# A change to a kernel

A Trainium2 kernel in Tile. Each change is traced through the code before it is run; then its result is given, and at the end why.

## The inputs

From the reference program:

~~~python
D_MODEL = 1024
BATCH = 1
SEQ = 1024
DEPTH = 2
MEM_LEN = 256
N_MIXERS = 4
GROUP_WIDTH = D_MODEL // N_MIXERS
HEAD_DIM = 64
GROUP_HEADS = GROUP_WIDTH // HEAD_DIM
Q_BLOCK = 128
RET_CHUNK = 128
RET_THETA = 10000.0
CONV_WIDTH = 4
LRU_C = 8.0
RWKV_W_RANK = 64
RWKV_A_RANK = 64
RWKV_V_RANK = 32
RWKV_G_RANK = 128
RWKV_GN_EPS = 64e-5
XATTN_HEADS = 4
XATTN_HEAD_DIM = D_MODEL // XATTN_HEADS
D_FF = 4 * D_MODEL
NORM_EPS = 1e-6
FOX_WIDTH = 3 * GROUP_WIDTH + GROUP_HEADS
LRU_WIDTH = 2 * GROUP_WIDTH
RWKV_WIDTH = 3 * GROUP_WIDTH + RWKV_W_RANK + RWKV_A_RANK + RWKV_G_RANK
RET_WIDTH = 4 * GROUP_WIDTH
FOX_OFF = 0
LRU_OFF = FOX_OFF + FOX_WIDTH
RWKV_OFF = LRU_OFF + LRU_WIDTH
RET_OFF = RWKV_OFF + RWKV_WIDTH
IN_WIDTH = RET_OFF + RET_WIDTH
kernel_name = 'hybrid_parallel_heads_decoder'
F32 = jnp.float32
~~~

The reference program's inputs, by name, type and shape:

~~~text
x: float32 [1, 1024, 1024]
mem: float32 [1, 256, 1024]
norm_mix_pre: float32 [2, 1024]
norm_mix_post: float32 [2, 1024]
norm_xa_pre: float32 [2, 1024]
norm_xa_post: float32 [2, 1024]
norm_mem: float32 [2, 1024]
norm_mlp_pre: float32 [2, 1024]
norm_mlp_post: float32 [2, 1024]
w_in: float32 [2, 1024, 3332]
w_out: float32 [2, 1024, 1024]
fox_f_bias: float32 [2, 4]
lru_conv_w: float32 [2, 4, 256]
lru_conv_b: float32 [2, 256]
lru_ra_w: float32 [2, 4, 64, 64]
lru_ra_b: float32 [2, 256]
lru_ri_w: float32 [2, 4, 64, 64]
lru_ri_b: float32 [2, 256]
lru_lambda: float32 [2, 256]
rwkv_mu: float32 [2, 1024]
rwkv_w0: float32 [2, 256]
rwkv_w2: float32 [2, 64, 256]
rwkv_a0: float32 [2, 256]
rwkv_a2: float32 [2, 64, 256]
rwkv_g2: float32 [2, 128, 256]
rwkv_k_k: float32 [2, 256]
rwkv_k_a: float32 [2, 256]
rwkv_r_k: float32 [2, 4, 64]
rwkv_gn_w: float32 [2, 256]
rwkv_gn_b: float32 [2, 256]
rwkv_v0: float32 [1, 256]
rwkv_v1: float32 [1, 256, 32]
rwkv_v2: float32 [1, 32, 256]
ret_gn_w: float32 [2, 256]
xa_wq: float32 [2, 1024, 1024]
xa_wk: float32 [2, 1024, 1024]
xa_wv: float32 [2, 1024, 1024]
xa_wo: float32 [2, 1024, 1024]
mlp_w1: float32 [2, 1024, 4096]
mlp_w2: float32 [2, 4096, 1024]
~~~

## The kernel

This version passes the check below. Parts that the changes do not touch are left out, as marked.

~~~python
from contextlib import ExitStack
import concourse.bass as bass
import concourse.tile as tile
from concourse import mybir
F32 = mybir.dt.float32
F32R = mybir.dt.float32r
BF16 = mybir.dt.bfloat16
AF = mybir.ActivationFunctionType
ALU = mybir.AluOpType
AX = mybir.AxisListType
PSUM = bass.MemoryType.PSUM
DRAM = bass.MemoryType.DRAM
D = 1024
S = 1024
MEM = 256
L = 2
G = 256
FF = 4096
EPS = 1e-6
GN_EPS = 64e-5
NT = S // 128
PP = {}
def _pp_layout():
    off = 0
    for name, n in (
        ("mu", 8), ("w0", 2), ("a0", 2), ("k_k", 2), ("k_a", 2), ("r_k", 2), ("v0", 2),
        ("conv_w", 8), ("conv_b", 2), ("ra_b", 2), ("ri_b", 2), ("lam", 2), ("ret_w", 2),
        ("gn_w", 4), ("gn_b", 4), ("f_b", 4),
    ):
        PP[name] = (off, n)
        off += n
    return off
NPP = _pp_layout()
class Kern:
    def __init__(self, ctx, tc, I, out):
        self.tc = tc
        self.nc = tc.nc
        self.I = I
        self.out = out
        pool = lambda name, **kw: ctx.enter_context(tc.tile_pool(name=name, **kw))
        self.cst = pool("cst", bufs=1)
        self.sm = pool("sm", bufs=2)
        self.big = pool("big", bufs=1)
        self.ps = pool("ps", bufs=1, space=PSUM)
# ... lines 45 to 49 left out
    def nm(self, s):
        self.n += 1
        return f"{s}_{self.n}"
    def open_region(self, name):
        if self.regctx is not None:
            self.regctx.close()
        self.regctx = ExitStack()
        self.reg = self.regctx.enter_context(self.tc.tile_pool(name=self.nm("reg" + name), bufs=1, reuse_waits="tile"))
    def slot(self, tag, shape=(128, 1024), dtype=F32, name="t"):
        return (self.reg if tag == "r" else self.big).tile(list(shape), dtype, name=self.nm(name), tag=tag, bufs=self.nb[tag])
    def psum(self, tag, shape=(128, 512), name="p"):
        full = self.ps.tile([128, 512], F32, name=self.nm(name), tag="ps_" + tag, bufs=self.npb[tag])
        n = 1
        for s in shape[1:]:
            n *= s
        ap = full[0:shape[0], 0:n]
        if len(shape) == 3:
            ap = ap.rearrange("p (a b) -> p a b", a=shape[1])
        elif len(shape) == 4:
            ap = ap.rearrange("p (a b c) -> p a b c", a=shape[1], b=shape[2])
        return ap
    def small(self, shape, tag, bufs=2):
        return self.sm.tile(list(shape), F32, name=self.nm(tag), tag=tag, bufs=bufs)
    def dram(self, shape, name):
        return self.dr.tile(list(shape), F32, name=self.nm(name), tag=self.nm("d" + name))
    def dma(self, out, in_):
        return self.nc.sync.dma_start(out, in_)
    def consts(self):
        nc = self.nc
        self.ident = self.cst.tile([128, 128], F32, name="ident")
        self.dma(self.ident, self.I["ident"])
        self.identb = self.cst.tile([128, 128], BF16, name="identb")
        nc.vector.tensor_copy(self.identb, self.ident)
        cm = self.slot("xs", (128, 128), name="cm")
        self.dma(cm, self.I["cmask"])
        self.cmaskb = self.cst.tile([128, 128], BF16, name="cmaskb")
        nc.vector.tensor_copy(self.cmaskb, cm)
        self.ones = self.cst.tile([128, 1], F32, name="ones")
        nc.vector.memset(self.ones, 1.0)
        self.neghalf = self.cst.tile([128, 8], F32, name="neghalf")
        nc.vector.memset(self.neghalf, -0.5)
        self.pp = self.cst.tile([128, L, NPP], F32, name="pp")
        self.dma(self.pp, self.I["pp"].rearrange("l p n -> p l n"))
        self.pd = self.cst.tile([128, L, 24], F32, name="pd")
        pp, pd = self.pp, self.pd
        def col(name):
            o, n = PP[name]
            return pp[:, :, o:o + n]
        for i, name in enumerate(("w0", "a0", "v0", "ra_b", "ri_b", "ret_w")):
            nc.vector.tensor_scalar(pd[:, :, 2 * i:2 * i + 2], col(name), 0.5, None, ALU.mult)
        nc.vector.tensor_scalar(pd[:, :, 12:14], col("k_a"), -1.0, 1.0, ALU.mult, ALU.add)
        nc.vector.tensor_scalar(pd[:, :, 16:24], col("mu"), -1.0, 1.0, ALU.mult, ALU.add)
        lam = col("lam")
        t = self.small([128, L, 2], "lam0", 1)
# ... lines 104 to 106 left out
        m = self.small([128, L, 2], "lam1", 1)
        nc.vector.tensor_scalar(m, lam, 0.0, None, ALU.min)
        nc.vector.tensor_tensor(m, m, t, ALU.subtract)
        nc.vector.tensor_scalar(pd[:, :, 14:16], m, -2.0, None, ALU.mult)
    def par(self, l, name, i, rows=slice(0, 128)):
        o, n = PP[name]
        return self.pp[rows, l, o + i:o + i + 1]
    def half(self, l, name, i):
        o = 2 * ("w0", "a0", "v0", "ra_b", "ri_b", "ret_w").index(name)
        return self.pd[:, l, o + i:o + i + 1]
    def split(self, h, lo, src):
        self.nc.scalar.copy(h, src)
        self.nc.vector.tensor_tensor(lo, src, h, ALU.subtract)
    def wunit(self, src, n=1024, tags=("wh", "wl")):
        raw = self.slot("wr", name="wraw")
        self.dma(raw[:, 0:n], src)
        h = self.slot(tags[0], dtype=F32R, name="wh")
        lo = self.slot(tags[1], dtype=F32R, name="wl")
        self.split(h[:, 0:n], lo[:, 0:n], raw[:, 0:n])
        return h, lo
    def mm3(self, ps, wh, wl, xh, xl, first, last):
        mm = self.nc.tensor.matmul
        mm(ps, wh, xl, start=first, stop=False)
        mm(ps, wh, xh, start=False, stop=False)
        mm(ps, wl, xh, start=False, stop=last)
    def mm3m(self, ps, xh, xl, wh, wl, first, last):
        mm = self.nc.tensor.matmul
        mm(ps, xl, wh, start=first, stop=False)
        mm(ps, xh, wh, start=False, stop=False)
        mm(ps, xh, wl, start=False, stop=last)
# ... lines 137 to 150 left out
    def rstd(self, ss, n, eps, k=1, ph=""):
        nc = self.nc
        t = self.small([128, max(k, 1)], "rs0" + ph, 3)
        nc.gpsimd.tensor_scalar(t[:, 0:k], ss, 1.0 / n, eps, ALU.mult, ALU.add)
        r = self.small([128, max(k, 1)], "rs1" + ph, 3)
        nc.gpsimd.tensor_tensor(r[:, 0:k], t[:, 0:k], self.neghalf[:, 0:k], ALU.pow)
        return r[:, 0:k]
    def gain(self, l, i):
        g = self.slot("g", name="gain")
        self.dma(g, self.I["gains"][l, i:i + 1, :].partition_broadcast(128))
        return g
    def new_hT(self, tag):
        r = []
        for half in range(2):
            r.append([
                tuple(self.slot(tag, (128, 2, 512), F32R, name="hT") for _ in range(2))
                for _ in range(4)
            ])
        return r
    def hT_half(self, tag):
        return [
            tuple(self.slot(tag, (128, 2, 512), F32R, name="hT") for _ in range(2))
            for _ in range(4)
        ]
    def pre_norm(self, x, g, dst, c0, pst="u"):
        nc = self.nc
        xs = self.slot("xs", name="xsn")
        ss = self.small([128, 1], "ssn", 3)
        nc.scalar.activation(xs, x, AF.Square, accum_out=ss)
        r = self.rstd(ss, D, EPS)
        nc.vector.scalar_tensor_tensor(xs, x, r, g, ALU.mult, ALU.mult)
        for b in range(2):
            pt = self.psum(pst, (128, 4, 128), "pt")
            for j in range(4):
                k = 4 * b + j
                nc.tensor.transpose(pt[:, j, :], xs[:, k * 128:(k + 1) * 128], self.ident)
            for j in range(2):
                h, lo = dst(2 * b + j)
                self.split(h[:, :, c0:c0 + 128], lo[:, :, c0:c0 + 128], pt[:, 2 * j:2 * j + 2, :])
    def post_norm(self, ya, yb, x, g):
        nc = self.nc
        ss = self.small([128, 2], "ssp", 3)
        jk = self.slot("xs", (128, 2, 512), name="junk")
        nc.scalar.activation(jk[:, 0], ya, AF.Square, accum_out=ss[:, 0:1])
        nc.scalar.activation(jk[:, 1], yb, AF.Square, accum_out=ss[:, 1:2])
        s1 = self.small([128, 1], "ssq", 3)
        nc.gpsimd.tensor_tensor(s1, ss[:, 0:1], ss[:, 1:2], ALU.add)
        r = self.rstd(s1, D, EPS)
        nc.vector.tensor_tensor(jk[:, 0], ya, g[:, 0:512], ALU.mult)
        nc.vector.tensor_tensor(jk[:, 1], yb, g[:, 512:1024], ALU.mult)
        nc.vector.scalar_tensor_tensor(x, jk.rearrange("p a b -> p (a b)"), r, x, ALU.mult, ALU.add)
    def load_x(self, xd, tt):
        x = self.slot("x", name="x")
        self.dma(x, xd[tt])
        return x
    def out_proj(self, w, src, gpost, gpre, xin, xout, tag):
        nc = self.nc
        y0d = [self.dram([128, 512], "y0") for _ in range(NT)]
        dst = [None, None]
        for n in range(2):
# ... lines 211 to 215 left out
            for tt in range(NT):
# ... lines 217 to 227 left out
                else:
# ... lines 229 to 233 left out
                    if tt % 4 == 0:
                        dst[half] = self.hT_half(tag)
                    self.pre_norm(x, gn, lambda kp: dst[half][kp], c0)
        return dst
    def mix_out(self, l, mixd, gpost, gpre, xin, xout):
        nc = self.nc
        w = self.I["w_out"][l]
        ws = [[], []]
        for n in range(2):
            for kp in range(4):
                u = self.wunit(w[n, kp], tags=("wh", "wl") if n == 0 else ("h", "h"))
                ws[n].append(tuple(t.rearrange("p (k c) -> p k c", k=2) for t in u))
        gp = self.gain(*gpost)
        gn = self.gain(*gpre)
        dst = [None, None]
        for tt in range(NT):
            half, c0 = tt // 4, (tt % 4) * 128
            raw = self.slot("wr", (128, 8, 128), name="mraw")
            for i in range(4):
                self.dma(raw[:, 2 * i:2 * i + 2], mixd[i][:, :, 128 * tt:128 * tt + 128].rearrange("a p t -> p a t"))
            mh = self.slot("h", (128, 8, 128), F32R, name="mh")
            ml = self.slot("h", (128, 8, 128), F32R, name="ml")
            self.split(mh, ml, raw)
            x = self.load_x(xin, tt)
            ps = [self.psum("d"), self.psum("u")]
            for n in range(2):
                for k in range(8):
                    wh, wl = ws[n][k // 2]
                    self.mm3m(ps[n], mh[:, k], ml[:, k], wh[:, k % 2], wl[:, k % 2], k == 0, k == 7)
            self.post_norm(ps[0], ps[1], x, gp)
            self.dma(xout[tt], x)
            if tt % 4 == 0:
                dst[half] = self.hT_half("r")
            self.pre_norm(x, gn, lambda kp: dst[half][kp], c0, "r")
        return dst
    def first_norm(self):
        gn = self.gain(0, 0)
        xin = self.xd[0]
        dst = [None, None]
        for tt in range(NT):
            half, c0 = tt // 4, (tt % 4) * 128
            if tt % 4 == 0:
                dst[half] = self.hT_half("h")
            x = self.load_x(xin, tt)
            self.pre_norm(x, gn, lambda kp: dst[half][kp], c0)
        return dst
    def spill(self, dst, half, ps, st, scale=1.0):
        nc = self.nc
        if half == 0:
            st[0] = self.slot("xs", name="spl")
        nc.scalar.activation(st[0][:, 512 * half:512 * half + 512], ps, AF.Copy, scale=scale)
        if half == 1:
            self.dma(dst, st[0])
    def w_in_fm(self, l, units, hT, dsts, scale=1.0):
        nc = self.nc
        W = self.I["w_fm"]
        def evac(m, half, ps):
            st = self.slot("xs", (128, 512), name="spl")
            nc.scalar.activation(st, ps, AF.Copy, scale=scale)
            self.dma(dsts[m][:, 512 * half:512 * half + 512], st)
        self.dense_fm([(i, W[l, m]) for i, m in enumerate(units)], hT, evac)
    def w_in_tm(self, hT, w, dst):
        nc = self.nc
        ws = [self.wunit(w[kp]) for kp in range(4)]
        ws = [tuple(t.rearrange("p (k c) -> p k c", k=2) for t in u) for u in ws]
        for tt in range(NT):
            half, c0 = tt // 4, (tt % 4) * 128
            ps = self.psum("d")
            for k in range(8):
                xh, xl = hT[half][k // 2]
                wh, wl = ws[k // 2]
                self.mm3m(ps, xh[:, k % 2, c0:c0 + 128], xl[:, k % 2, c0:c0 + 128], wh[:, k % 2], wl[:, k % 2],
                          k == 0, k == 7)
            st = self.slot("xs", (128, 512), name="spt")
            nc.scalar.copy(st, ps)
            self.dma(dst[tt], st)
    def w_in_vf(self, l, hT, dst):
        nc = self.nc
        W = self.I["w_vf"]
        ws = []
        for k0, n in ((0, 3), (3, 3), (6, 2)):
            h, lo = self.wunit(W[l, :, k0 * 260:(k0 + n) * 260], n * 260)
            for j in range(n):
                ws.append((h[:, j * 260:(j + 1) * 260], lo[:, j * 260:(j + 1) * 260]))
        for tt in range(NT):
            half, c0 = tt // 4, (tt % 4) * 128
            ps = self.psum("d", (128, 260))
            for k in range(8):
                xh, xl = hT[half][k // 2]
                wh, wl = ws[k]
                self.mm3m(ps, xh[:, k % 2, c0:c0 + 128], xl[:, k % 2, c0:c0 + 128], wh, wl, k == 0, k == 7)
            st = self.slot("xs", (128, 260), name="spt")
            nc.scalar.copy(st, ps)
            self.dma(dst[tt], st)
    def q(self, shape=(128, 2, 256), name="rq", dtype=F32):
        return self.reg.tile(list(shape), dtype, name=self.nm(name), tag="q", bufs=32)
    def rwkv_setup(self, l, proj, vout, vfirst, mixd):
        st = dict(l=l, proj=proj, vout=vout, vfirst=vfirst, mixd=mixd)
        halo = self.small([128, 8, 1], f"halo{l}", 1)
        self.nc.vector.memset(halo, 0.0)
        M = self.small([128, 2, 64], "M", 2)
        self.nc.vector.memset(M, 0.0)
        c = self.q((128, 512), "rwc")
        self.dma(c, self.I["rwkc"][:, 0:512])
# ... lines 338 to 349 left out
    def rwkv_prep(self, st, qr):
        nc = self.nc
        V, A, P, T = nc.vector, nc.scalar, nc.gpsimd, nc.tensor
        l, proj, halo = st["l"], st["proj"], st["halo"]
        vout, vfirst = st["vout"], st["vfirst"]
        tsl = slice(256 * qr, 256 * qr + 256)
        c2 = lambda ap: ap.rearrange("p a b -> p (a b)")
        ch = lambda ap: ap.rearrange("p (c t) -> p c t", c=4)
        R = self.q
        BON = st["bon"]
        o = dict(qr=qr)
        def shifted(i, E):
            raw = R(name="raw")
            for ct in range(2):
                self.dma(raw[:, ct], proj[2 * i + ct][:, tsl])
            d = R(name="mixd")
            for ct in range(2):
                A.activation(d[:, ct], raw[:, ct], AF.Copy, scale=self.pd[:, l, 16 + 2 * i + ct:17 + 2 * i + ct])
# ... lines 368 to 384 left out
        c1 = -0.5 * float(2.718281828459045 ** -0.5)
        V.tensor_scalar(c2(ld), c2(ld), c1, c1, ALU.mult, ALU.add)
        for ct in range(2):
            V.tensor_tensor_scan(cum[:, ct], st["scm"], ld[:, ct], 0.0, ALU.mult, ALU.add)
        Pt = ld
        A.activation(c2(Pt), c2(cum), AF.Exp)
        A.activation(c2(cum), c2(cum), AF.Exp, scale=-1.0)
        Pinv = cum
        pend = self.small([128, 2, 4], "pend", 3)
# ... lines 394 to 397 left out
        for ct in range(2):
            T.matmul(pu[:, ct], st["w2a2"][64:128, ct * 128:ct * 128 + 128], wg[64:128, 0], start=True, stop=True)
            A.activation(a[:, ct], pu[:, ct], AF.Tanh, bias=self.half(l, "a0", ct), scale=0.5)
        V.tensor_scalar(c2(a), c2(a), 0.5, 0.5, ALU.mult, ALU.add)
        gt = R(name="g")
        pu = self.psum("r", (128, 2, 256))
# ... lines 404 to 431 left out
        for ct in range(2):
            V.tensor_scalar(q[:, ct], a[:, ct], self.par(l, "k_a", ct), self.pd[:, l, 12 + ct:13 + ct],
                            ALU.mult, ALU.add)
        V.tensor_tensor(c2(k), c2(k), c2(q), ALU.mult)
        AR = [R((128, 4, 2, 64), name="AR") for _ in range(2)]
        BK = [R((128, 4, 2, 64), name="BK") for _ in range(2)]
        V.tensor_tensor(c2(a), c2(kn), c2(a), ALU.mult)
        for ct in range(2):
            V.scalar_tensor_tensor(AR[ct][:, :, 0, 1:64], ch(Pt[:, ct])[:, :, 0:63], -1.0, ch(kn[:, ct])[:, :, 1:64],
# ... lines 441 to 451 left out
        Ar = [R((128, 4, 2, 64), name="Ar") for _ in range(2)]
        td = self.dram([32, 32, 32], "td")
        for ct in range(2):
            for h in range(2):
                pa = self.psum("r", (128, 4, 128))
                rs = slice(64 * h, 64 * h + 64)
                for c in range(4):
                    T.matmul(pa[:, c], BK[ct][rs, c], AR[ct][rs, c], start=True, stop=True)
                mk = lambda i: st["msk"][:, 64 * i:64 * i + 64].unsqueeze(1).to_broadcast([128, 4, 64])
                V.tensor_tensor(Aa[ct][:, :, h, :], pa[:, :, 0:64], mk(0), ALU.mult)
                V.tensor_tensor(Ar[ct][:, :, h, :], pa[:, :, 64:128], mk(1), ALU.mult)
# ... lines 463 to 467 left out
        X = [R((128, 4, 128), name="X") for _ in range(2)]
# ... lines 469 to 477 left out
        if l > 0:
# ... lines 479 to 485 left out
            for ct in range(2):
                T.matmul(pu[:, ct], st["v2"][:, ct * 128:ct * 128 + 128], vm[0:32], start=True, stop=True)
                A.activation(vg[:, ct], pu[:, ct], AF.Tanh, bias=self.half(l, "v0", ct), scale=0.5)
            V.tensor_scalar(c2(vg), c2(vg), 0.5, 0.5, ALU.mult, ALU.add)
            vf = R(name="vf")
            for ct in range(2):
                self.dma(vf[:, ct], vfirst[ct][:, tsl])
            P.tensor_tensor(c2(vf), c2(vf), c2(v), ALU.subtract)
            P.tensor_tensor(c2(vf), c2(vf), c2(vg), ALU.mult)
            V.tensor_tensor(c2(v), c2(v), c2(vf), ALU.add)
        for ct in range(2):
            self.dma(vout[ct][:, tsl], v[:, ct])
# ... lines 498 to 503 left out
    def rwkv_solve(self, st, o):
        nc = self.nc
        V, A, P, T = nc.vector, nc.scalar, nc.gpsimd, nc.tensor
        R = self.q
        Aa, td, qr = o["Aa"], o["td"], o["qr"]
        B = R((32, 2, 16, 16), name="Tb")
# ... lines 510 to 516 left out
        for t in range(15, 0, -1):
# ... lines 518 to 520 left out
            V.tensor_tensor(Ri[:, :, 0:t, t:16], Ri[:, :, 0:t, t:16], tmp[:, :, 0:t, 0:n], ALU.add)
        rd = self.dram([32, 2, 16, 16], "rd")
        self.dma(rd, Ri)
        w1 = R((128, 2, 8, 32), name="Ds")
# ... lines 525 to 534 left out
        for h in range(2):
            for b in range(2):
                rs = slice(64 * h + 32 * b, 64 * h + 32 * b + 32)
                for ct in range(2):
                    P.tensor_tensor(N1[rs, 4 * ct:4 * ct + 4], Aa[ct][rs, :, h, 32 * b:32 * b + 32],
                                    st["m16"][rs].unsqueeze(1).to_broadcast([32, 4, 32]), ALU.mult)
        flat = lambda ap: ap.rearrange("p a b -> p (a b)")
        V.transpose(flat(DT), flat(Ds))
        pq = self.psum("r", (128, 8, 32))
# ... lines 544 to 577 left out
        W = [R((128, 2, 2, 2, 64), name="W") for _ in range(2)]
# ... lines 579 to 598 left out
    def rwkv_chain(self, st, o):
        nc = self.nc
        V, A, P, T = nc.vector, nc.scalar, nc.gpsimd, nc.tensor
        AR, Ar, X, Rs, W, AkV, pend = (o[n] for n in ("AR", "Ar", "X", "Rs", "W", "AkV", "pend"))
        M = st["M"]
        heads = [(ct, h, slice(64 * h, 64 * h + 64)) for ct in range(2) for h in range(2)]
        for c in range(4):
# ... lines 606 to 609 left out
            MP = self.small([128, 2, 64], "MP", 1)
            P.tensor_tensor(MP, M, pend[:, :, c:c + 1].to_broadcast([128, 2, 64]), ALU.mult)
            Z = self.small([128, 2, 64], "Z", 2)
# ... lines 613 to 629 left out
            M = Mn
        st["M"] = M
    def rwkv_out(self, st, o):
        nc = self.nc
        V, A, P, T = nc.vector, nc.scalar, nc.gpsimd, nc.tensor
        l, qr = st["l"], o["qr"]
        c2 = lambda ap: ap.rearrange("p a b -> p (a b)")
        Y = o["AkV"]
        Y3 = Y.rearrange("p c a i -> p (c a) i")
# ... lines 639 to 649 left out
        for ct in range(2):
# ... lines 651 to 653 left out
            for h in range(2):
                A.activation(ro[64 * h:64 * h + 64, ct].rearrange("p (c t) -> p c t", c=4),
                             py[:, :, 64 * h:64 * h + 64], AF.Identity,
                             bias=self.par(l, "gn_b", 2 * ct + h, slice(0, 64)),
                             scale=self.par(l, "gn_w", 2 * ct + h, slice(0, 64)))
        P.tensor_tensor(c2(ro), c2(ro), c2(o["bv"]), ALU.add)
        P.tensor_tensor(c2(ro), c2(ro), c2(o["g"]), ALU.mult)
        self.dma(st["mixd"][2][:, :, 256 * qr:256 * qr + 256].rearrange("a p t -> p a t"), ro)
    def lru(self, l, proj, mixd):
        nc = self.nc
        V, A, P, T = nc.vector, nc.scalar, nc.gpsimd, nc.tensor
        wt = self.small([128, 2, 2, 64], "lrw", 1)
        self.dma(wt.rearrange("p a b c -> p (a b c)"), self.I["lru_w"][l])
        for ct in range(2):
# ... lines 668 to 671 left out
            ti = self.slot("g", name="lti")
            cw = lambda j: self.par(l, "conv_w", 2 * j + ct)
            V.tensor_scalar(xc, xb, cw(3), self.par(l, "conv_b", ct), ALU.mult, ALU.add)
            for j in range(3):
# ... lines 676 to 706 left out
            V.scalar_tensor_tensor(hs, hs, 0.5, gq, ALU.mult, ALU.mult)
            self.dma(mixd[1][ct], hs)
    def ret(self, l, tmq, tmv, mixd):
        nc = self.nc
        V, A, P, T = nc.vector, nc.scalar, nc.gpsimd, nc.tensor
        H = lambda shape=(128, 512), name="re": self.q(shape, name)
# ... lines 713 to 725 left out
        for tt in range(NT):
# ... lines 727 to 739 left out
            rt = H()
            g4 = lambda ap: ap.rearrange("p (g e d) -> p g e d", g=8, e=2)
            V.tensor_tensor(g4(rt)[:, :, 0], g4(xc)[:, :, 0], g4(xs)[:, :, 1], ALU.subtract)
            P.tensor_tensor(g4(rt)[:, :, 1], g4(xs)[:, :, 0], g4(xc)[:, :, 1], ALU.add)
# ... lines 744 to 751 left out
            qx = xs[:, 0:256].rearrange("p (a n) -> p a n", a=2)
            V.tensor_tensor(qx, pt[:, 0:2], xi, ALU.mult)
            inn = H((128, 4, 128))
            for h in range(2):
                pi = self.psum("d", (128, 2, 128))
                rs = slice(64 * h, 64 * h + 64)
                for ct in range(2):
                    T.matmul(pi[:, ct], qk[rs, 2 + ct], qk[rs, ct], start=True, stop=True)
                V.tensor_tensor(inn[:, h:4:2], pi, dm[:, h:4:2], ALU.mult)
            po = self.psum("d", (128, 256))
            for ct in range(2):
                T.matmul(po[:, 128 * ct:128 * ct + 128], qx[:, ct], Rb[:, ct], start=True, stop=False)
                for h in range(2):
                    c0 = 128 * ct + 64 * h
                    T.matmul(po[:, c0:c0 + 64], inn[:, 2 * ct + h], v[:, c0:c0 + 64], start=False, stop=h == 1)
            if tt < NT - 1:
                pk = self.psum("d", (128, 2, 64))
                for ct in range(2):
                    for h in range(2):
                        c0 = 128 * ct + 64 * h
                        T.matmul(pk[64 * h:64 * h + 64, ct], kz[:, c0:c0 + 64], v[:, c0:c0 + 64], start=True, stop=True)
                for ct in range(2):
                    for h in range(2):
                        rs = slice(64 * h, 64 * h + 64)
                        V.scalar_tensor_tensor(Rb[rs, ct, rs], Rb[rs, ct, rs], dec[rs, ct:ct + 1], pk[rs, ct],
                                               ALU.mult, ALU.add)
            y = xs[:, 256:512]
            A.activation(y, po, AF.Square)
            ss = self.small([128, 4], "ress", 2)
            V.tensor_reduce(ss, y.rearrange("p (h d) -> p h d", h=4), AX.X, ALU.add)
            r = self.rstd(ss, 64, EPS, 4, "t")
            V.tensor_tensor(y.rearrange("p (h d) -> p h d", h=4), po.rearrange("p (h d) -> p h d", h=4),
                            r.unsqueeze(2).to_broadcast([128, 4, 64]), ALU.mult)
            A.activation(sg, g, AF.Tanh, scale=0.5)
            V.scalar_tensor_tensor(sg, sg, 1.0, g, ALU.add, ALU.mult)
            P.tensor_tensor(y, y, sg, ALU.mult)
            py = self.psum("d", (128, 2, 128))
            for ct in range(2):
                T.transpose(py[:, ct], y[:, 128 * ct:128 * ct + 128], self.ident)
                A.activation(ost[ct][:, (tt % 4) * 128:(tt % 4) * 128 + 128], py[:, ct], AF.Copy,
                             scale=self.half(l, "ret_w", ct))
            if tt % 4 == 3:
                t0 = 512 * (tt // 4)
                for ct in range(2):
                    self.dma(mixd[3][ct][:, t0:t0 + 512], ost[ct])
    def fox(self, l, qkd, vfd, mixd):
        nc = self.nc
        V, A, P, T = nc.vector, nc.scalar, nc.gpsimd, nc.tensor
        H = lambda shape=(128, 1024), dtype=F32, name="fo": self.slot("h", shape, dtype, name=name)
        f = self.small([128, 8, 4], "fz", 1)
        for tt in range(NT):
            self.dma(f[:, tt], vfd[tt][:, 256:260])
        o, _ = PP["f_b"]
        V.tensor_tensor(f, f, self.pp[:, l, o:o + 4].unsqueeze(1).to_broadcast([128, 8, 4]), ALU.add)
        e = self.small([128, 8, 4], "fe", 1)
        A.activation(e, f, AF.Abs)
        A.activation(e, e, AF.Exp, scale=-1.0)
        A.activation(e, e, AF.Ln, bias=1.0)
        V.tensor_scalar(f, f, 0.0, None, ALU.min)
        V.tensor_tensor(f, f, e, ALU.subtract)
        lf = self.slot("x", (4, 1024), name="lf")
        for b in range(2):
            pf = self.psum("u", (4, 512))
            for j in range(4):
                T.transpose(pf[:, 128 * j:128 * j + 128], f[:, 4 * b + j], self.ident)
            A.copy(lf[:, 512 * b:512 * b + 512], pf)
        one = self.small([4, 1], "fone", 1)
        P.memset(one, 1.0)
        cum = self.slot("x", (4, 1024), name="cum")
        V.tensor_tensor_scan(cum, one.to_broadcast([4, 1024]), lf, 0.0, ALU.mult, ALU.add)
        c2 = [self.slot("g", (4, 1024), F32R, name="cs") for _ in range(2)]
        self.split(c2[0], c2[1], cum)
        f32 = lambda ap: ap.bitcast(F32)
        vt = []
        for k0 in range(0, NT, 4):
            raw = self.slot("wr", (128, 4, 4, 64), name="fvr")
            for j in range(4):
                self.dma(raw[:, j], vfd[k0 + j][:, 0:256].rearrange("p (h d) -> p h d", h=4))
            for j in (0, 2):
                v = H((128, 2, 4, 128), F32R)
                self.split(v[:, :, :, 0:64], v[:, :, :, 64:128], raw[:, j:j + 2])
                vt.append(v)
        def load(h):
            ct, rows = h // 2, slice(64 * (h % 2), 64 * (h % 2) + 64)
            lo, hi = slice(0, 64), slice(64, 128)
            raw = self.slot("wr", name="fqr")
            for r in (lo, hi):
                self.dma(raw[r], qkd[ct][rows])
            q1, q2 = H(dtype=F32R), H((97, 1024), F32R)
            A.copy(q1, raw)
            A.copy(q2[lo], raw[lo])
            V.tensor_tensor(q1[hi], raw[hi], q1[hi], ALU.subtract)
            P.memset(f32(q2[64:97]), -1.0)
            P.memset(f32(q2[64:65]), 0.0)
            raw = self.slot("wr", name="fkr")
            for r in (lo, hi):
                self.dma(raw[r], qkd[2 + ct][rows])
            k1, k2 = H(dtype=F32R), H((97, 1024), F32R)
            A.copy(k1, raw)
            V.tensor_tensor(k2[lo], raw[lo], k1[lo], ALU.subtract)
            P.memset(f32(k2[64:97]), 0.0)
            P.memset(f32(k2[64:67]), 1.0)
            P.memset(f32(k2[96:97]), 1.0)
            for i in range(2):
                self.dma(f32(q2[65 + i:66 + i]), f32(c2[i][h:h + 1]))
                self.dma(f32(k2[67 + i:68 + i]), f32(c2[i][h:h + 1]))
            return q1, q2, k1, k2
        def row_max(h, b):
            q1, q2, k1, k2 = qk[h]
            mc = self.small([128, 4], "fmc", 3)
            sm = self.small([128, 4, 2], "fsm", 3)
            for j in range(4):
                qi = 4 * b + j
                qs = slice(128 * qi, 128 * qi + 128)
                mx = self.small([128, 2], "fmx", 4)
                pss = []
                for bb in range(b + 1):
                    n = min(512, 128 * (qi + 1) - 512 * bb)
                    last = bb == b
                    ks = slice(512 * bb, 512 * bb + n)
                    ps = self.psum("u", (128, n))
                    pss.append(ps)
                    T.matmul(ps, q1[:, qs], k1[:, ks], start=True, stop=False)
                    T.matmul(ps, q2[0:69, qs], k2[0:69, ks], start=False, stop=not last)
                    if last:
                        T.matmul(ps[:, n - 128:n], self.identb, self.cmaskb, start=False, stop=True)
                    V.tensor_reduce(mc[:, j:j + 1] if b == 0 else mx[:, bb:bb + 1], ps, AX.X, ALU.max, negate=True)
                if b == 1:
                    V.tensor_tensor(mc[:, j:j + 1], mx[:, 0:1], mx[:, 1:2], ALU.min)
                for bb, ps in enumerate(pss):
                    A.activation(ps, ps, AF.Exp, bias=mc[:, j:j + 1], accum_out=sm[:, j, bb:bb + 1])
            rz = self.small([128, 4], "frz", 6)
            if b == 1:
                V.tensor_tensor(sm[:, :, 0], sm[:, :, 0], sm[:, :, 1], ALU.add)
            V.reciprocal(rz, sm[:, :, 0])
            pm = self.psum("u", (1, 512))
            for j in range(4):
                T.transpose(pm[:, 128 * j:128 * j + 128], mc[:, j:j + 1], self.ident)
            bs = slice(512 * b, 512 * b + 512)
            A.copy(q2[96:97, bs], pm)
            V.tensor_tensor(q2[64:65, bs], pm, q2[96:97, bs], ALU.subtract)
            return rz
        def values(h, b):
            q1, q2, k1, k2 = qk[h]
            po = self.psum("r")
            nk = 4 * b + 4
            for kt in range(nk):
                q0 = max(0, 128 * kt - 512 * b)
                ps = self.psum("d")
                diag = kt >= 4 * b
                ks, qs = slice(128 * kt, 128 * kt + 128), slice(512 * b + q0, 512 * b + 512)
                T.matmul(ps[:, q0:512], k1[:, ks], q1[:, qs], start=True, stop=False)
                T.matmul(ps[:, q0:512], k2[:, ks], q2[:, qs], start=False, stop=not diag)
                if diag:
                    T.matmul(ps[:, q0:q0 + 128], self.cmaskb, self.identb, start=False, stop=True)
                e = self.q((128, 512), "fe")
                ph = self.q((128, 512), "fph", F32R)
                pl = self.q((128, 512), "fpl", F32R)
                cs = slice(q0, 512)
                A.activation(e[:, cs], ps[:, cs], AF.Exp)
                self.split(ph[:, cs], pl[:, cs], e[:, cs])
                v = vt[kt // 2][:, kt % 2, h]
                T.matmul(po[:, cs], v, ph[:, cs], start=kt == 0, stop=False)
                T.matmul(po[:, cs], v, pl[:, cs], start=False, stop=kt == nk - 1)
            dg = self.q((128, 4, 128), "fdg")
            P.tensor_tensor(dg, self.ident.unsqueeze(1).to_broadcast([128, 4, 128]),
                            rz[h, b].unsqueeze(2).to_broadcast([128, 4, 128]), ALU.mult)
            pb = self.psum("d", (64, 512))
            T.matmul(pb, self.ones.to_broadcast([128, 64]), dg.rearrange("p a b -> p (a b)"), start=True, stop=True)
            ot = self.q((64, 512), name="fot")
            A.copy(ot, po[64:128])
            V.tensor_tensor(ot, ot, po[0:64], ALU.add)
            V.tensor_tensor(ot, ot, pb, ALU.mult)
            self.dma(mixd[0][h // 2][64 * (h % 2):64 * (h % 2) + 64, 512 * b:512 * b + 512], ot)
        qk, rz = [None] * 4, {}
        qk[0] = load(0)
        qk[1] = load(1)
        for b in range(2):
            rz[0, b] = row_max(0, b)
        for h in range(4):
            if h < 3:
                for b in range(2):
                    rz[h + 1, b] = row_max(h + 1, b)
            for b in range(2):
                values(h, b)
            if h < 2:
                qk[h + 2] = load(h + 2)
    def mem_kv(self, l, tag):
        nc = self.nc
        V, A, P, T = nc.vector, nc.scalar, nc.gpsimd, nc.tensor
        gm = self.gain(l, 6)
        mT = [tuple(self.slot(tag, (128, 4, 256), F32R, name="mT") for _ in range(2)) for _ in range(2)]
        for mt in range(2):
            x = self.slot("x", name="mem")
            self.dma(x, self.I["mem"][128 * mt:128 * mt + 128])
            self.pre_norm(x, gm, lambda kp: tuple(t[:, 2 * (kp % 2):2 * (kp % 2) + 2, :] for t in mT[kp // 2]),
                          128 * mt)
        kd = [self.dram([128, 4, 256], "kd") for _ in range(2)]
        for m in range(8):
            wh, wl = (w.rearrange("p (k c) -> p k c", k=8) for w in self.wunit(self.I["xa_wk"][l, m]))
            ps = self.psum("u", (128, 256))
            for k in range(8):
                xh, xl = mT[k // 4]
                self.mm3(ps, wh[:, k], wl[:, k], xh[:, k % 4], xl[:, k % 4], k == 0, k == 7)
            st = self.slot("xs", (128, 256), name="kst")
            A.copy(st, ps)
            self.dma(kd[m // 4][:, m % 4], st)
        vd = [self.dram([128, D], "vd") for _ in range(2)]
        for n in range(2):
            ws = [self.wunit(self.I["xa_wv"][l, n, kp]) for kp in range(4)]
            ws = [tuple(t.rearrange("p (k c) -> p k c", k=2) for t in u) for u in ws]
            for mt in range(2):
                ps = self.psum("u")
                for k in range(8):
                    xh, xl = mT[k // 4]
                    wh, wl = ws[k // 2]
                    sl = slice(128 * mt, 128 * mt + 128)
                    self.mm3m(ps, xh[:, k % 4, sl], xl[:, k % 4, sl], wh[:, k % 2], wl[:, k % 2], k == 0, k == 7)
                st = self.slot("xs", (128, 512), name="vst")
                A.copy(st, ps)
                self.dma(vd[mt][:, 512 * n:512 * n + 512], st)
        return kd, vd
    def xattn(self, l, hT, kv, tq, to):
        nc = self.nc
        V, A, P, T = nc.vector, nc.scalar, nc.gpsimd, nc.tensor
        kT = [self.slot(tq, (128, 4, 256), name="kT") for _ in range(2)]
        vM = [self.slot(tq, name="vM") for _ in range(2)]
        for t, d in zip(kT + vM, kv[0] + kv[1]):
            self.dma(t, d)
        q = [[None] * 4 for _ in range(2)]
        def evac(m, half, ps):
            if m % 2 == 0:
                q[half][m // 2] = self.slot(tq, (128, 2, 512), name="xq")
            A.activation(q[half][m // 2][:, m % 2], ps, AF.Copy, scale=1.0 / 16)
        def attend(half):
            pT = [self.slot(tq, (128, 2, 512), name="xpT") for _ in range(4)]
            for t in range(4):
                sl = slice(128 * t, 128 * t + 128)
                p = self.slot("xs", (128, 4, 256), name="xp")
                sm = self.small([128, 4], "xsm", 2)
                ri = self.small([128, 4], "xri", 2)
                for hp in range(2):
                    ps = self.psum("u", (128, 2, 256))
                    for j in range(2):
                        h = 2 * hp + j
                        for i in range(2):
                            m = 2 * h + i
                            T.matmul(ps[:, j], q[half][h][:, i, sl], kT[m // 4][:, m % 4], start=i == 0, stop=i == 1)
                    mx = self.small([128, 2], "xmx", 3)
                    V.tensor_reduce(mx, ps, AX.X, ALU.max, negate=True)
                    for j in range(2):
                        h = 2 * hp + j
                        A.activation(p[:, h], ps[:, j], AF.Exp, bias=mx[:, j:j + 1], accum_out=sm[:, h:h + 1])
                    V.reciprocal(ri[:, 2 * hp:2 * hp + 2], sm[:, 2 * hp:2 * hp + 2])
                    for j in range(2):
                        h = 2 * hp + j
                        V.tensor_scalar(p[:, h], p[:, h], ri[:, h:h + 1], None, ALU.mult)
                for hp in range(2):
                    pp_ = self.psum("u", (128, 4, 128))
                    for j in range(4):
                        T.transpose(pp_[:, j], p[:, 2 * hp + j // 2, 128 * (j % 2):128 * (j % 2) + 128], self.ident)
                    A.copy(pT[2 * hp][:, :, sl], pp_[:, 0:2])
                    V.tensor_copy(pT[2 * hp + 1][:, :, sl], pp_[:, 2:4])
            oT = self.hT_half(to)
            for h in range(4):
                for j in range(2):
                    ps = self.psum("u")
                    for mt in range(2):
                        c0 = 256 * h + 128 * j
                        T.matmul(ps, vM[mt][:, c0:c0 + 128], pT[h][:, mt], start=mt == 0, stop=mt == 1)
                    hh, ll = oT[h]
                    self.split(hh[:, j], ll[:, j], ps)
            return oT
        un = [(m, self.I["xa_wq"][l, m]) for m in range(8)]
        self.dense_fm(un[0:4], hT, evac)
        ws = self.dense_fm(un[4:8], hT, evac, halves=(0,))
        o0 = attend(0)
        self.dense_fm(un[4:8], hT, evac, halves=(1,), ws=ws)
        return [o0, attend(1)]
    def mlp(self, l, hT, gpost, gpre, xin, xout, last):
        nc = self.nc
        V, A, P, T = nc.vector, nc.scalar, nc.gpsimd, nc.tensor
# ... lines 1034 to 1036 left out
        for b in range(nblk):
            hid = [None] * 4
            def evac(m, half, ps):
                if half == 0:
                    hid[m] = tuple(self.slot("r", dtype=F32R, name="hid") for _ in range(2))
                hh, ll = hid[m]
                sl = slice(512 * half, 512 * half + 512)
                t = self.slot("xs", (128, 2, 512), name="hr")
                A.activation(t[:, 0], ps, AF.Relu)
                V.scalar_tensor_tensor(t[:, 1], ps, 0.0, t[:, 0], ALU.max, ALU.mult)
                self.split(hh[:, sl], ll[:, sl], t[:, 1])
# ... lines 1048 to 1052 left out
            for tt in range(NT):
# ... lines 1054 to 1066 left out
                if b == nblk - 1:
# ... lines 1068 to 1070 left out
                    if not last:
                        if tt % 4 == 0:
                            dst[half] = self.hT_half("h")
                        self.pre_norm(x, gn, lambda kp: dst[half][kp], c0)
        return dst
    def run(self, nl=L, upto=99):
        I = self.I
        tiles = lambda ap: [ap[128 * t:128 * t + 128] for t in range(NT)]
        self.consts()
        self.xd = [tiles(I["x"])] + [[self.dram([128, D], "x") for _ in range(NT)] for _ in range(3 * L - 1)]
        self.xd.append(tiles(self.out))
        self.open_region("k")
        hT = self.first_norm()
        vfirst = None
        for l in range(nl):
            hT = self.layer(l, hT, vfirst)
            vfirst = self.vout
        self.regctx.close()
    def layer(self, l, hT, vfirst):
        I = self.I
        last = l == L - 1
        pj = [self.dram([128, S], "pj") for _ in range(16)]
        mixd = [self.dram([2, 128, S], "mx") for _ in range(4)]
        tq = [self.dram([128, 512], "tq") for _ in range(NT)]
        tv = [self.dram([128, 512], "tv") for _ in range(NT)]
        vf = [self.dram([128, 260], "vf") for _ in range(NT)]
        vout = [self.dram([128, S], "vo") for _ in range(2)]
        self.vout = vout
        self.open_region("m")
        self.w_in_fm(l, range(0, 8), hT, pj[0:8])
        st = self.rwkv_setup(l, pj, vout, vfirst, mixd)
        oq = [None] * 4
        oq[0] = self.rwkv_prep(st, 0)
        self.rwkv_solve(st, oq[0])
        for i in range(4):
            if i < 3:
                oq[i + 1] = self.rwkv_prep(st, i + 1)
            self.rwkv_chain(st, oq[i])
            if i < 3:
                self.rwkv_solve(st, oq[i + 1])
            self.rwkv_out(st, oq[i])
            if i == 0:
                self.w_in_fm(l, range(12, 16), hT, pj[12:16])
                self.lru(l, pj[12:16], mixd)
            if i == 1:
                self.w_in_fm(l, range(8, 10), hT, pj[8:10], 0.125)
                self.w_in_fm(l, range(10, 12), hT, pj[10:12])
                self.w_in_vf(l, hT, vf)
            if i == 2:
                self.w_in_tm(hT, I["w_ret"][l, 0], tq)
                self.w_in_tm(hT, I["w_ret"][l, 1], tv)
            if i == 2:
                self.ret(l, tq, tv, mixd)
        kv = self.mem_kv(l, "h")
        self.fox(l, pj[8:12], vf, mixd)
        self.open_region("a")
        x = self.xd[3 * l:3 * l + 4]
        hT = self.mix_out(l, mixd, (l, 1), (l, 2), x[0], x[1])
        oT = self.xattn(l, hT, kv, "h", "r")
        hT = self.out_proj(I["xa_wo"][l], oT, (l, 3), (l, 4), x[1], x[2], "h")
        return self.mlp(l, hT, (l, 5), None if last else (l + 1, 0), x[2], x[3], last)
def _host(inp):
    import numpy as np
    f = np.float32
    g = {k: np.asarray(v) for k, v in inp.items()}
    A = {}
    A["x"] = np.ascontiguousarray(g["x"][0])
    A["mem"] = np.ascontiguousarray(g["mem"][0])
    A["gains"] = np.stack([g["norm_mix_pre"], g["norm_mix_post"], g["norm_xa_pre"], g["norm_xa_post"],
                           g["norm_mlp_pre"], g["norm_mlp_post"], g["norm_mem"]], axis=1)
    def stat(w):
        l, k, n = w.shape
        return np.ascontiguousarray(
            w.reshape(l, k // 128, 128, n // 128, 128).transpose(0, 3, 2, 1, 4)).reshape(l, n // 128, 128, k)
    def mov(w):
        l, k, n = w.shape
        return np.ascontiguousarray(
            w.reshape(l, k // 256, 2, 128, n // 512, 512).transpose(0, 4, 1, 3, 2, 5)
        ).reshape(l, n // 512, k // 256, 128, 1024)
    w = g["w_in"]
    F, LR, RW, RE = 0, 772, 1284, 2308
    A["w_fm"] = stat(np.concatenate([w[:, :, RW:RW + 1024], w[:, :, 0:512], w[:, :, LR:LR + 512]], axis=2))
    vf = w[:, :, 512:772]
    A["w_vf"] = np.ascontiguousarray(vf.reshape(L, 8, 128, 260).transpose(0, 2, 1, 3)).reshape(L, 128, 2080)
    A["w_ret"] = mov(w[:, :, RE:RE + 1024])
    A["w_out"] = mov(g["w_out"])
    A["xa_wo"] = mov(g["xa_wo"])
    A["xa_wv"] = mov(g["xa_wv"])
    A["xa_wk"] = stat(g["xa_wk"])
    A["xa_wq"] = stat(g["xa_wq"])
    A["mlp_w1"] = stat(g["mlp_w1"])
    A["mlp_w2"] = np.ascontiguousarray(g["mlp_w2"]).reshape(L, 32, 128, 1024)
    rw = np.zeros((L, 128, 1024), f)
    rw[:, 0:64, 0:256] = g["rwkv_w2"]
    rw[:, 64:128, 0:256] = g["rwkv_a2"]
    rw[:, :, 256:512] = g["rwkv_g2"]
    rw[1:, :, 512:576] = g["rwkv_v1"].reshape(L - 1, 2, 128, 32).transpose(0, 2, 1, 3).reshape(L - 1, 128, 64)
    rw[1:, 0:32, 576:832] = g["rwkv_v2"]
    A["rw_w"] = rw
    lw = np.zeros((L, 128, 2, 2, 64), f)
# ... lines 1171 to 1176 left out
    def put(name, v, l0=0):
        o, n = PP[name]
        v = np.asarray(v)
        pp[l0:, :, o:o + n] = v.reshape(v.shape[0], n, 128).transpose(0, 2, 1)
    put("mu", g["rwkv_mu"])
    for nme in ("w0", "a0", "k_k", "k_a"):
# ... lines 1183 to 1196 left out
    A["pp"] = pp
    A["ident"] = np.eye(128, dtype=f)
    i = np.arange(128)
    A["cmask"] = np.where(i[None, :] <= i[:, None], f(0), f(-1e30)).astype(f)
# ... lines 1201 to 1210 left out
    half = 32
    inv = (f(1.0) / (f(10000.0) ** np.linspace(0.0, 1.0, half, dtype=f))).astype(f)
    ang = (np.arange(S, dtype=f)[:, None] * inv[None, :]).astype(f)
    cos, sin = np.cos(ang), np.sin(ang)
    tab = np.stack([cos, sin, cos * f(0.125), sin * f(0.125)], axis=1).astype(f)
    A["rot"] = np.ascontiguousarray(tab.reshape(8, 128, 128).transpose(1, 0, 2)).reshape(128, 1024)
    lg = np.log(f(1.0) - f(2.0) ** (f(-5.0) - np.arange(4, dtype=f))).astype(f)
    n = np.arange(128, dtype=f)
    diff = n[:, None] - n[None, :]
    rc = np.zeros((128, 774), f)
# ... lines 1221 to 1223 left out
        ps = slice(64 * (h % 2), 64 * (h % 2) + 64)
# ... lines 1225 to 1227 left out
    A["retc"] = rc
    return {k: np.ascontiguousarray(v, dtype=f) for k, v in A.items()}
def kernel(**inputs):
    import numpy as np
    import concourse.bacc as bacc
    from concourse.bass_utils import run_bass_kernel_spmd
    arrays = _host(inputs)
    nc = bacc.Bacc("TRN2", target_bir_lowering=False, num_devices=1)
    aps = {k: nc.dram_tensor("in_" + k, v.shape, F32, kind="ExternalInput").ap() for k, v in arrays.items()}
    out = nc.dram_tensor("out", (S, D), F32, kind="ExternalOutput").ap()
    with tile.TileContext(nc) as tc, ExitStack() as ctx:
        Kern(ctx, tc, aps, out).run()
    r = run_bass_kernel_spmd(nc, [{"in_" + k: v for k, v in arrays.items()}], core_ids=[0])
    return np.asarray(r.results[0]["out"]).reshape(1, S, D)
~~~

## The check

Each version is built for the chip and then run in the instruction-level simulator with its race detector on. The run must end, and the outputs must be finite and agree with the reference within bounds. A version can fail by a data race, a semaphore race, a deadlock, NaN or inf, wrong values, a read of memory that it has not written, or a refusal by the build. The simulator fills memory that was never written with NaN and refuses most reads of bytes that still belong to an earlier tile. Tile gives a tile its slot at its first write; tiles of one tag take their slots in the order in which the code first writes them, while other ready work may be reordered; a deadlock over slots is found when the kernel is built.

## Change 1, to the kernel above

~~~diff
--- before.py
+++ after.py
@@ -794,10 +794,9 @@
                 t0 = 512 * (tt // 4)
                 for ct in range(2):
                     self.dma(mixd[3][ct][:, t0:t0 + 512], ost[ct])
-    def fox(self, l, qkd, vfd, mixd):
+    def fox_gates(self, l, vfd):
         nc = self.nc
         V, A, P, T = nc.vector, nc.scalar, nc.gpsimd, nc.tensor
-        H = lambda shape=(128, 1024), dtype=F32, name="fo": self.slot("h", shape, dtype, name=name)
         f = self.small([128, 8, 4], "fz", 1)
         for tt in range(NT):
             self.dma(f[:, tt], vfd[tt][:, 256:260])
@@ -821,6 +820,14 @@
         V.tensor_tensor_scan(cum, one.to_broadcast([4, 1024]), lf, 0.0, ALU.mult, ALU.add)
         c2 = [self.slot("g", (4, 1024), F32R, name="cs") for _ in range(2)]
         self.split(c2[0], c2[1], cum)
+        cd = [self.dram([4, 1024], "cd") for _ in range(2)]
+        for i in range(2):
+            self.dma(cd[i], c2[i].bitcast(F32))
+        return cd
+    def fox(self, l, qkd, vfd, c2, mixd, fill):
+        nc = self.nc
+        V, A, P, T = nc.vector, nc.scalar, nc.gpsimd, nc.tensor
+        H = lambda shape=(128, 1024), dtype=F32, name="fo": self.slot("h", shape, dtype, name=name)
         f32 = lambda ap: ap.bitcast(F32)
         vt = []
         for k0 in range(0, NT, 4):
@@ -853,8 +860,8 @@
             P.memset(f32(k2[64:67]), 1.0)
             P.memset(f32(k2[96:97]), 1.0)
             for i in range(2):
-                self.dma(f32(q2[65 + i:66 + i]), f32(c2[i][h:h + 1]))
-                self.dma(f32(k2[67 + i:68 + i]), f32(c2[i][h:h + 1]))
+                self.dma(f32(q2[65 + i:66 + i]), c2[i][h:h + 1])
+                self.dma(f32(k2[67 + i:68 + i]), c2[i][h:h + 1])
             return q1, q2, k1, k2
         def row_max(h, b):
             q1, q2, k1, k2 = qk[h]
@@ -926,17 +933,22 @@
         qk, rz = [None] * 4, {}
         qk[0] = load(0)
         qk[1] = load(1)
+        next(fill)
         for b in range(2):
             rz[0, b] = row_max(0, b)
+            next(fill)
         for h in range(4):
             if h < 3:
                 for b in range(2):
                     rz[h + 1, b] = row_max(h + 1, b)
+                    next(fill, None)
             for b in range(2):
                 values(h, b)
             if h < 2:
                 qk[h + 2] = load(h + 2)
-    def mem_kv(self, l, tag):
+        for _ in fill:
+            pass
+    def mem_kv(self, l, tag, kd, vd):
         nc = self.nc
         V, A, P, T = nc.vector, nc.scalar, nc.gpsimd, nc.tensor
         gm = self.gain(l, 6)
@@ -946,8 +958,10 @@
             self.dma(x, self.I["mem"][128 * mt:128 * mt + 128])
             self.pre_norm(x, gm, lambda kp: tuple(t[:, 2 * (kp % 2):2 * (kp % 2) + 2, :] for t in mT[kp // 2]),
                           128 * mt)
-        kd = [self.dram([128, 4, 256], "kd") for _ in range(2)]
+        yield
         for m in range(8):
+            if m == 3 or m == 6:
+                yield
             wh, wl = (w.rearrange("p (k c) -> p k c", k=8) for w in self.wunit(self.I["xa_wk"][l, m]))
             ps = self.psum("u", (128, 256))
             for k in range(8):
@@ -956,8 +970,8 @@
             st = self.slot("xs", (128, 256), name="kst")
             A.copy(st, ps)
             self.dma(kd[m // 4][:, m % 4], st)
-        vd = [self.dram([128, D], "vd") for _ in range(2)]
         for n in range(2):
+            yield
             ws = [self.wunit(self.I["xa_wv"][l, n, kp]) for kp in range(4)]
             ws = [tuple(t.rearrange("p (k c) -> p k c", k=2) for t in u) for u in ws]
             for mt in range(2):
@@ -970,7 +984,6 @@
                 st = self.slot("xs", (128, 512), name="vst")
                 A.copy(st, ps)
                 self.dma(vd[mt][:, 512 * n:512 * n + 512], st)
-        return kd, vd
     def xattn(self, l, hT, kv, tq, to):
         nc = self.nc
         V, A, P, T = nc.vector, nc.scalar, nc.gpsimd, nc.tensor
@@ -1116,13 +1129,14 @@
                 self.w_in_fm(l, range(8, 10), hT, pj[8:10], 0.125)
                 self.w_in_fm(l, range(10, 12), hT, pj[10:12])
                 self.w_in_vf(l, hT, vf)
+                fg = self.fox_gates(l, vf)
             if i == 2:
                 self.w_in_tm(hT, I["w_ret"][l, 0], tq)
                 self.w_in_tm(hT, I["w_ret"][l, 1], tv)
             if i == 2:
                 self.ret(l, tq, tv, mixd)
-        kv = self.mem_kv(l, "h")
-        self.fox(l, pj[8:12], vf, mixd)
+        kv = [self.dram([128, 4, 256], "kd") for _ in range(2)], [self.dram([128, D], "vd") for _ in range(2)]
+        self.fox(l, pj[8:12], vf, fg, mixd, self.mem_kv(l, "h", *kv))
         self.open_region("a")
         x = self.xd[3 * l:3 * l + 4]
         hT = self.mix_out(l, mixd, (l, 1), (l, 2), x[0], x[1])
~~~

### Trace

1. The diff, in order.
   - The first half of `fox` becomes `fox_gates(l, vfd)`. It uses small tags `fz`, `fe`, `fone`, slots `x` (`lf`, `cum`) and `g` (`c2`), and PSUM `u`.
   - Two new DRAM tiles `cd`, [4,1024], are filled by DMA from `c2` and returned.
   - `fox` takes `c2` (now the DRAM pair) and `fill`. `load` reads `c2[i][h:h+1]` without a bitcast.
   - `next(fill)` is placed after the two loads, after each first `row_max`, and (with a default) after each later `row_max`. A final loop drains `fill`.
   - `mem_kv` becomes a generator with yields; `kd` and `vd` arrive as arguments.
   - `layer` calls `fox_gates` at `i == 1` and builds `kv` before `fox`.

2. Names moved by the split. `fox_gates` uses `f`, `e`, `lf`, `one`, `cum`, `c2`, `PP`, `V`, `A`, `P`, `T`, all defined in it. It does not use `H` or `f32`. `fox` defines `H` and `f32` anew and reads none of `f`, `cum`, `lf`. `l` is still an argument. No name is left dangling.

3. Is `vfd` written before `fox_gates` reads it? `self.w_in_vf(l, hT, vf)` stands directly above. It writes all 260 columns of `dst[tt]` for tt = 0..7, and the gates read `vfd[tt][:, 256:260]`. Both are accesses to the same DRAM tiles in code order, so the tile dependency on each `vf` tile carries the wait.

4. `self.dma(cd[i], c2[i].bitcast(F32))`. The source is [4,1024], fully written by `split(c2[0], c2[1], cum)`: ScalarE writes the high part, VectorE the low part. Float32 goes to float32 after the bitcast, so there is no cast. That matters because the Trainium skill's DMA page ties casting to GpSimd and this DMA is on sync. Slot tiles already take view methods directly (`one.to_broadcast`, `self.ident.unsqueeze`, `jk.rearrange`), and bitcast is used on slices of the same kind, so calling it on the whole view raises no visible objection.

5. Reads of `cd`. For h = 0, `c2[0][0:1]` is row 0, [1,1024], into `q2[65:66]`; i = 1 gives `q2[66:67]`. K side: rows 67 and 68. For h = 3 the row is 3, the last of four. Each DRAM row was stored whole. The DMA page warns that two DMAs through one queue are not ordered, so store then load needs a completion wait. `cd` tiles come from the same `self.dram` pool as `pj` and `kd`, whose store and reload are tracked per tile; the dependency on `cd[i]` supplies that wait. The memsets over rows 64..96 still precede these DMAs on the same q2/k2 tiles. The closing line is `return cd`: exactly the written tiles are handed on.

6. Is the earlier position of the gates safe for slots? `c2` takes two `g` slots and `lf`, `cum` two `x` slots, as before. Formerly `c2` stayed live until the last `load`; now its last read is the DMA to `cd`. At `i == 1` the only other holders could be tiles kept by `rwkv_setup`, which is partly left out. What is printed of the setup uses `self.q` and `small`. `lru` already finished at `i == 0`. `rwkv_prep` as printed uses `q`, small and PSUM `r`. Nothing printed keeps a `g` or `x` tile across this point.

7. Generator count by hand. Yields: Y1 after both `pre_norm` calls, Y2 at m = 3, Y3 at m = 6, Y4 at n = 0, Y5 at n = 1, then the end.
   - next 1, after the loads: gain, `mT`, stop at Y1.
   - next 2, after `row_max(0,0)`: m = 0..2. next 3, after `row_max(0,1)`: m = 3..5. Both lack a default, but the generator still has Y3 ahead, so no StopIteration.
   - h = 0: next 4 does m = 6,7; next 5 does n = 0.
   - h = 1: next 6 does n = 1 and ends, absorbed by `None`. Later calls return `None`; the final loop does nothing.
   All 8 K units and both V halves are emitted.

8. Tag `h`, the tightest place. `mT` is now live together with fox. Before the first next: `vt` 4 tiles (two k0 values, two j values each), `load(0)` 4, `load(1)` 4, so 12. `mT` adds 4, giving 16. Is 16 available? `nb` is in left-out lines, but `first_norm` returns both halves of `hT_half("h")`: 4 pairs are 8 tiles per half, 16 tiles live together. The earlier version passes, so the tag has at least 16 slots. The count fits exactly.

9. Does `load(2)` then stick? It comes at the end of h = 0 with `mT` still needed for n = 1. It wants four slots. `qk[0]` is read last by `values(0, 1)`, issued before `load(2)`; its four slots are released without needing anything later. Live: vt 4, qk1 4, mT 4, qk2 4 = 16. `load(3)`, after h = 1, can use `qk[1]` or `mT`, both finished by then. `hT`, the former owner of the 16, is last read by `w_in_tm` at `i == 2`. Every wait points to earlier code; no cycle forms.

10. The other shared tags during interleaving.
   - PSUM `u`: `row_max` ends with `pm` read by `A.copy` and a VectorE subtract before its return, so at each next no `u` tile awaits later code. `values` uses `r` and `d` and runs between yields.
   - `wh`/`wl`: fox takes none. The n pass holds four of each, all inside one segment between yields, with no unit carried over a yield that a later reader needs.
   - `wr`: each `load` raw is consumed in the load.
   - `g`: `gm` is consumed before Y1. `x`: the `mem` tile likewise. `xs`: each staging tile is stored at once.
   - small tags `ssn`, `rs0`, `rs1` are not used by fox; `rz` has 6 buffers and its use order is unchanged. At h = 0, rz(0,·) and rz(1,·) make four live; at h = 1, rz(1,·), rz(2,·) again four.

11. `mT` contents. For mt = 0, b = 0 gives kp 0,1 into `mT[0]`, b = 1 gives kp 2,3 into `mT[1]`, columns 0..127; mt = 1 fills 128..255. Both are emitted before Y1, so m = 0 reads a complete operand. The lambda is called inside `pre_norm`, not after a suspension.

12. PSUM neighbours. Accumulating groups of the interleaved code each own a full [128,512] fp32 tile, one bank. The Trainium skill's PSUM page says `first_mm` clears the bank in the written quadrants. Does a mem_kv group open inside a fox group's bank? Fox's `po` in `values` is tag `r`, and no next falls inside `values` or inside `row_max`. Banks are distinct per live tile, so no partial sum is cleared.

13. `kv` shapes. The assignment makes a tuple of two lists; `*kv` passes `kd`, `vd`; `xattn` still evaluates `kv[0] + kv[1]` as lists. `kd[m // 4][:, m % 4]` covers 4 columns of each of two tiles; `vd[mt]` gets columns 0..511 at n = 0 and 512..1023 at n = 1. All are written before `open_region("a")` and read in `xattn` under the same tiles.

14. Weighing. No fault was found on the printed lines. The riskiest new access is the first write of `mT` while `vt` and two head loads are live, exactly 16 `h` tiles. It is closed by `dst[half] = self.hT_half("h")` in `first_norm`, which already needs 16, and by `values(0, 1)` preceding `load(2)`. The residual doubt is whether hidden setup tiles hold `g` or `x` slots at `i == 1`. The forecast is that the version passes.

Verdict before the run: it passes the check (chance of passing: 87 in 100).

### Result

The version passed the check.

## Why change 1 passed

A near version deadlocked:

~~~text
DeadlockException: Deadlock detected!
Tile gain_1025_5127 (needed by I-5128, InstDMACopy from kernel.py::76) is waiting for a slot of tag 'g' of pool 'big' (bufs=2); all of that tag's slots are held by cs_674_3331, cs_675_3332.
Tile x_1494_6786 (needed by I-6787, InstDMACopy from kernel.py::76) is waiting for a slot of tag 'x' of pool 'big' (bufs=2); all of that tag's slots are held by mem_1030_5133, mem_1037_5161.
Tile wraw_1119_5569 (needed by I-5570, InstDMACopy from kernel.py::76) is waiting for a slot of tag 'wr' of pool 'big' (bufs=2); all of that tag's slots are held by wraw_1097_5462, wraw_1114_5535.
[cut]
~~~

From that version to this one:

~~~diff
--- before.py
+++ after.py
@@ -821,5 +821,8 @@
         c2 = [self.slot("g", (4, 1024), F32R, name="cs") for _ in range(2)]
         self.split(c2[0], c2[1], cum)
-        return c2
+        cd = [self.dram([4, 1024], "cd") for _ in range(2)]
+        for i in range(2):
+            self.dma(cd[i], c2[i].bitcast(F32))
+        return cd
     def fox(self, l, qkd, vfd, c2, mixd, fill):
         nc = self.nc
@@ -858,6 +861,6 @@
             P.memset(f32(k2[96:97]), 1.0)
             for i in range(2):
-                self.dma(f32(q2[65 + i:66 + i]), f32(c2[i][h:h + 1]))
-                self.dma(f32(k2[67 + i:68 + i]), f32(c2[i][h:h + 1]))
+                self.dma(f32(q2[65 + i:66 + i]), c2[i][h:h + 1])
+                self.dma(f32(k2[67 + i:68 + i]), c2[i][h:h + 1])
             return q1, q2, k1, k2
         def row_max(h, b):
~~~

The tight place is tag `g`, which the near version's message gives `bufs=2`. `fox_gates` fills both slots with `c2`, and inside `fox` the first `next(fill)` runs `gm = self.gain(l, 6)`, which needs one. In the near version `load` still read the SBUF `c2` for every head, so the slots stayed held until `load(3)`, emitted after `values(1, 1)`. The message names this: `gain_1025_5127` waits while `cs_674_3331` and `cs_675_3332` hold both.

The cycle closes because `load(2)` and `load(3)` need `h` tiles first written after `mT`, and `wr` tiles first written after weight units of `mem_kv` that are emitted before them. The `mT` tiles cannot be written until `pre_norm` has the gain. The waits on `x` and `wr` are likely consequences.

Here `self.dma(cd[i], c2[i].bitcast(F32))` is the last read of `c2`, emitted at `i == 1`. Both `g` slots then free without any later code, and `load` reads rows of `cd`. In the starting kernel `mem_kv` ran wholly before `fox`, so its gain was done before `cs` existed. The rule is Tile's slot order, as given in the check and shown by the message.

On a chip. No chip run of this version is shown, and a pass in the simulator leaves that open.

The trace in hindsight. The forecast was right. Steps 6 and 10 carry the decisive facts: "now its last read is the DMA to `cd`" and "`gm` is consumed before Y1". They were never joined into the `c2` against gain conflict, and step 14 ranked the 16 `h` tiles as the riskiest place instead. Step 4 is false in one clause: "Slot tiles already take view methods directly (`one.to_broadcast`, `self.ident.unsqueeze`": `one` comes from `self.small` and `ident` from `self.cst`; only `jk` in that list is a slot tile. Step 2 is also false in one clause: `PP` is not defined in `fox_gates` but at module level, which leaves its conclusion standing. The generator count and the 12 + 4 = 16 `h` tiles recount correctly. Step 6's freedom of `g` and `x` partly rested on the left-out setup; the pass settles that doubt and the legality of the bitcast for this check.

To carry over. When work that takes a slot is moved between the first write and last read of tiles of the same tag, count the slots held there, and check whether the reads that free them come in later code that itself needs slots queued behind the moved work.
